# A change to a kernel

A Trainium2 kernel in raw Bass. Each change is traced through the code before it is run; then its result is given, and at the end why.

## The inputs

From the reference program:

~~~python
D_MODEL = 1024
BATCH = 1
SEQ = 512
DEPTH = 1
DEC_BATCH = 8
DEC_SEQ = 4
PAST_LEN = 4096
PAGE_SIZE = 128
H_A = 4
DV_A = D_MODEL // H_A
DK_A = DV_A // 2
CHUNK = 64
F_BIAS_LO = 3.0
F_BIAS_HI = 6.0
V_DIM = 128
H_B = D_MODEL // V_DIM
NOPE_DIM = 128
ROPE_DIM = 64
Q_LORA = 256
KV_LORA = 128
ROPE_THETA = 10000.0
Q_BLOCK = 128
SM_SCALE = (NOPE_DIM + ROPE_DIM) ** -0.5
D_FF = 2816
EPS = 1e-6
POOL_NUM = 5
POOL_DEN = 4
IN_SPLITS = (H_A * DK_A, H_A * DK_A, H_A * DV_A, H_A, H_A, H_A * DV_A, Q_LORA, KV_LORA, ROPE_DIM, D_MODEL, D_MODEL)
IN_COLS = 2 * H_A * DK_A + 2 * H_A * DV_A + 2 * H_A + Q_LORA + KV_LORA + ROPE_DIM + 2 * D_MODEL
kernel_name = "mlstm_mla_macaron_sandwich_step"
~~~

The reference program's inputs, by name, type and shape:

~~~text
x_prompt: float32 [1, 512, 1024]
x_sample: float32 [8, 4, 1024]
cache_kv_latent: float32 [1, 320, 128, 128]
cache_k_rope: float32 [1, 320, 128, 64]
state_mlstm_C: float32 [1, 8, 4, 256, 128]
state_mlstm_n: float32 [1, 8, 4, 128]
state_mlstm_m: float32 [1, 8, 4]
page_table: int32 [8, 32]
norm_ffn1_pre: float32 [1, 1024]
norm_ffn1_post: float32 [1, 1024]
w_ffn1_gu: float32 [1, 1024, 5632]
w_ffn1_down: float32 [1, 2816, 1024]
norm_mix_pre: float32 [1, 1024]
norm_mix_post: float32 [1, 1024]
w_in: float32 [1, 1024, 5576]
b_gates: float32 [1, 8]
w_uq: float32 [1, 256, 1536]
norm_q_lat: float32 [1, 256]
norm_kv_lat: float32 [1, 128]
w_uk: float32 [1, 128, 8, 128]
w_uv: float32 [1, 128, 8, 128]
norm_mlstm_h: float32 [1, 1024]
w_out: float32 [1, 1024, 1024]
norm_ffn2_pre: float32 [1, 1024]
norm_ffn2_post: float32 [1, 1024]
w_ffn2_gu: float32 [1, 1024, 5632]
w_ffn2_down: float32 [1, 2816, 1024]
~~~

## The kernel

This version passes the check below. Parts that the changes do not touch are left out, as marked.

~~~python
from contextlib import ExitStack
import concourse.bass as bass
from concourse import mybir
F32 = mybir.dt.float32
F32R = mybir.dt.float32r
I32 = mybir.dt.int32
ACT = mybir.ActivationFunctionType
ALU = mybir.AluOpType
AX = mybir.AxisListType
P = 128
D = 1024
KD = D // P
SEQ = 512
NB, TS = 8, 4
NS = NB * TS
T = SEQ + NS
# ... lines 17 to 20 left out
HB = 8
ROPE = 64
# ... lines 23 to 33 left out
SBUF_START, SBUF_END = 16512, 229344
UNIT = 11 * P
# ... lines 36 to 51 left out
K_ID, K_PERM, K_MT, K_MQ, K_COS, K_SIN, K_BM, K_SMQ, K_SEL, K_SMT, K_OH = (
# ... lines 53 to 88 left out
class Ring:
    def __init__(self, banks):
        self.banks, self.n, self.at = banks, 0, {}
# ... lines 92 to 101 left out
    def bank(self, name):
        return self.banks[self.at[name][0] % 2]
# ... lines 104 to 106 left out
    def filled(self, name, trip=0):
        return self.index(name, trip) + 1
    def taken(self, name, trip=0):
        return self.index(name, trip) + 1
def layer(nc, xT, w_gu1, w_dn1, w_in, w_out, w_gu2, w_dn2, w_pair, w_uv, vecs_d, consts_d, c0, m0_d, pages_d,
# ... lines 112 to 115 left out
    with ExitStack() as ctx:
        def sem(name):
            return ctx.enter_context(nc.semaphore(name))
        cursor = [SBUF_START]
        def size(shape):
            n = 4
            for s in shape[1:]:
                n *= s
            return (n + 31) // 32 * 32
        def at(name, shape, where, dt=F32):
            assert where + size(shape) <= SBUF_END, (name, where + size(shape) - SBUF_END)
            return nc.alloc_sbuf_tensor_at(name, shape, dt, offset=where)
        def put(name, shape, dt=F32):
            t = at(name, shape, cursor[0], dt)
            cursor[0] += size(shape)
            return t
        RAW_AT = cursor[0]
        raw = put("w_raw", [P, 2, UNIT])
        raw_r, raw_f = at("w_raw_r", [P, 2 * UNIT], RAW_AT, F32R), at("w_raw_f", [P, 2 * UNIT], RAW_AT)
        W_HI_AT = cursor[0]
        whi = put("w_hi", [P, 2, UNIT], F32R)
        W_LO_AT = cursor[0]
        wlo = put("w_lo", [P, 2, UNIT], F32R)
        w_pair1 = [at(f"w_pair1{i}", [P, 2 * QW], b + size([P, UNIT])) for i, b in enumerate((W_HI_AT, W_LO_AT))]
        GT_AT = cursor[0]
        gt = put("gt", [P, 2, T])
        SG_AT = cursor[0]
        sg = put("sg", [P, 2, T])
# ... lines 144 to 150 stand in the diff
        rt = put("rt", [P, T])
        rpre = put("rpre", [P, T])
        s2_lo = at("s2_lo", [P, QW], cursor[0], F32R)
        rpost = put("rpost", [P, T])
        s1_lo = at("s1_lo", [P, QW], cursor[0], F32R)
        tmp = put("tmp", [P, T])
# ... lines 157 to 160 left out
        X_AT = cursor[0]
        xhi = put("x_hi", [P, KD, T], F32R)
        XL_AT = cursor[0]
        xlo = put("x_lo", [P, KD, T], F32R)
        y_ffn = at("y_ffn", [P, KD, T], XL_AT)
        pair_w = at("pair_w", [P, 7, 2, QW], X_AT, F32R)
        pair_s = at("pair_s", [P, 3, QW], X_AT + size([P, 14 * QW]))
        assert X_AT + size([P, 17 * QW]) <= cursor[0]
        Z_AT = cursor[0]
# ... lines 170 to 178 left out
        W4LO_AT = cursor[0]
        w4lo = [at("w4_lo0", [P, KD // 2 * P], RT_AT, F32R), put("w4_lo1", [P, KD // 2 * P], F32R)]
        cursor[0] = Z_AT
        pg = [put("pg0", [P, 4, 4, PGW]), put("pg1", [P, 4, 4, PGW])]
        PG_END = cursor[0]
# ... lines 184 to 186 left out
        OL_AT = cursor[0]
        olat = put("olat", [P, HB, T])
        W_AT = cursor[0]
# ... lines 190 to 192 left out
        wp_odd = at("wp_odd", [P, 1024], cursor[0])
        probT = put("probT", [P, 2, SEQ])
        CQ_AT = cursor[0]
        cqlo = at("cq_lo", [P, 2, T], cursor[0], F32R)
# ... lines 197 to 207 stand in the diff
        ptab = put("ptab", [1, NB * NPG], I32)
        sst = put("sst", [P, 32])
# ... lines 210 to 212 left out
        OA_AT = cursor[0]
        o_acc = put("o_acc", [P, P])
        o_fin = put("o_fin", [P, P])
        qxs = at("qxs", [P, 3 * NS], OA_AT)
        rs1 = at("rs1", [P, NS], OA_AT + size([P, P]))
        rs2 = at("rs2", [P, NS], OA_AT + size([P, P]) + size([P, NS]))
        cursor[0] = OL_AT
        rowt = put("rowt", [4, 6, T])
        ifraw = put("ifraw", [4, 2, T])
        cursor[0] = W_AT
        rows = put("rows", [P, T])
        ckvraw = put("ckvraw", [P, T])
# ... lines 225 to 231 stand in the diff
        pt = put("pt", [P, NT, SEQ])
        hn = put("hn", [P, NT + 1, DV])
        st = put("st", [P, NB * 257])
        assert cursor[0] <= PG_END
        cursor[0] = W_AT
# ... lines 237 to 246 left out
        wuv = put("wuv", [P, HB * P])
        assert cursor[0] <= CQ_AT
        cursor[0] = CQ_AT
# ... lines 250 to 268 left out
        A = Ring([ctx.enter_context(nc.psum_tensor(f"bank_a{i}", [P, 512], F32)) for i in range(2)])
# ... lines 270 to 303 left out
        a_ready, a_read = sem("a_ready"), sem("a_read")
# ... lines 305 to 312 left out
        vchain, achain, pchain = sem("vchain"), sem("achain"), sem("pchain")
# ... lines 314 to 317 left out
        head0_landed = sem("head0_landed")
        hl_clear, hl_high, hl_split = sem("hl_clear"), sem("hl_high"), sem("hl_split")
# ... lines 320 to 326 stand in the diff
            sem("rtok_scaled"), sem("nmd_ready"), sem("e_ready"), sem("qpad_ready"), sem("akb_ready"))
        ss_ready, rs_ready, hs_ready = sem("ss_ready"), sem("rs_ready"), sem("hs_ready")
        st_landed, st_out = sem("st_landed"), sem("st_out")
        small_out = sem("small_out")
# ... lines 331 to 343 stand in the diff
            sem("sum_made"), sem("form_made"), sem("pair_hi"), sem("pair_split"), sem("pair_used"))
        first_kept, part_taken, gate_done = sem("first_kept"), sem("part_taken"), sem("gate_done")
# ... lines 346 to 353 left out
        cos, sin = consts[:, K_COS:K_COS + T], consts[:, K_SIN:K_SIN + T]
# ... lines 355 to 371 left out
        SQ_ADDED = dict(f1pre=0, f1post=8, mpre=14, mpost=26, f2pre=32, f2post=44)
# ... lines 373 to 377 left out
        def f32(ap):
            return ap.bitcast(F32)
# ... lines 380 to 470 left out
        HI_FIRST = [A11, A12, A22, S1, S2, S4, S3]
# ... lines 472 to 490 left out
        def _(sp):
# ... lines 492 to 542 left out
            def weight_stage(name, start=0):
# ... lines 544 to 557 left out
                lo = 1 if start else 0
# ... lines 559 to 580 left out
            def dense(n):
                for _ in range(n):
                    next(feed, None)
# ... lines 584 to 588 left out
            sp.dma_start(wp[:], w_pair[0]).then_inc(pair_landed[0], 16)
# ... lines 590 to 607 left out
            for p in range(HB // 2):
                dense(18)
                if p < 3:
                    sp.wait_ge(a_ready, A.filled(f"qls{p}"))
# ... lines 612 to 621 stand in the diff
            sp.dma_start(pm_out, sml[0:4, 49:50]).then_inc(small_out, 16)
            sp.dma_start(sm_out, sml[0:4, 56:64]).then_inc(small_out, 16)
# ... lines 624 to 633 left out
            for p in range(HB // 2):
                if p == 0:
                    dense(12)
                if p + 1 < HB // 2:
                    sp.wait_ge(a_ready, A.filled(f"ql{p}1"))
                    sp.dma_start(wp[:], w_pair[p + 1]).then_inc(pair_landed[0], 16)
# ... lines 640 to 652 left out
            sp.wait_ge(v_read, V.taken(f"o{HB - 1}"))
# ... lines 654 to 685 left out
            sp.dma_start(pC_out, pC[:]).then_inc(small_out, 16)
# ... lines 687 to 692 left out
                sp.dma_start(yT[:, 4 * j:4 * j + 4, HALF[0]], x[:, 4 * j:4 * j + 4, HALF[0]]).then_inc(x_out, 16)
            for j in range(4):
# ... lines 695 to 701 stand in the diff
                if A.earlier(name, trip) is not None:
                    pe.wait_ge(a_read, A.earlier(name, trip))
                return A.bank(name)
# ... lines 705 to 708 left out
            def unit(U, slot, G, pair, hi, lo, tiles, first, last, ready=None, ready_at=0):
# ... lines 710 to 712 left out
                for n, k in enumerate(tiles):
                    if ready is not None:
                        pe.wait_ge(ready, ready_at + n + 1)
                    for term, (w, v) in enumerate(((whi, hi), (whi, lo), (wlo, hi))):
# ... lines 717 to 760 left out
            def first_three(name, norm):
# ... lines 762 to 771 left out
                def step(j, s):
                    k, cols = steps[s]
                    hi, lo = tile_of(j, k)
# ... lines 775 to 1009 left out
            def dense(n):
                for _ in range(n):
                    next(feed, None)
# ... lines 1013 to 1029 left out
            pe.wait_ge(lat_ready, 1)
            blocks(bank_a("ct"), tiles_of(ckvT)).then_inc(a_ready, 1)
            nc.tensor.transpose(bank_a("cts")[0:NS, 0:P], ckvT[:, SEQ:T], ident).then_inc(a_ready, 1)
            dense(24)
            pe.wait_ge(cq_ready, 2)
            for p in range(HB // 2):
# ... lines 1036 to 1047 left out
                b = bank_a(f"qls{p}")
# ... lines 1049 to 1055 left out
            blocks(bank_a("rw"), tiles_of(rows)).then_inc(a_ready, 1)
            four_times(bank_a("rws"), rows[:, SEQ:T]).then_inc(a_ready, 1)
            dense(48)
            def query(p, m):
                pe.wait_ge(wp_split, p + 1)
# ... lines 1061 to 1075 stand in the diff
                if p < HB // 2:
                    if h % 2 and late:
                        latent_queries(p)
                    else:
                        query(p, 2 * (h % 2) + late)
            def two_scores(h, i):
# ... lines 1082 to 1098 stand in the diff
                    .then_inc(a_ready, 1)
            def values(h, i):
# ... lines 1101 to 1167 left out
            pe.wait_ge(a_read, A.taken(f"qls{HB // 2 - 1}"))
            pe.wait_ge(qs_done, HB // 2)
# ... lines 1170 to 1175 left out
            for p in range(HB // 2):
                if p % 2 == 0:
                    sample_new(PER * (p // 2))
                for h in (2 * p, 2 * p + 1):
# ... lines 1180 to 1189 left out
                    next_query(h, 0)
# ... lines 1191 to 1197 left out
                    turn(h, 3)
                    values(h, 2)
# ... lines 1200 to 1208 stand in the diff
            def head_first(h):
                if h:
# ... lines 1211 to 1214 left out
                nc.tensor.matmul(bank_a(f"bm{h}")[:, 0:SEQ], sel_hl[:, h, :], rows_hl[:],
                                 start=True, stop=True).then_inc(a_ready, 1)
                b = bank_a(f"bs{h}")
                nc.tensor.matmul(b[:, 0:NS], sel[:, h, :], rows2[0:4, SEQ:T], start=True, stop=True)
                nc.tensor.matmul(b[:, NS:72], sel[:, h, :], sml[0:4, 0:40], start=True, stop=True).then_inc(a_ready, 1)
            def head_keys(h):
                k = qk[:, h % 2, 1, :]
                blocks(bank_a(f"kt{h}"), tiles_of(k)).then_inc(a_ready, 1)
                four_times(bank_a(f"kts{h}"), k[:, SEQ:T]).then_inc(a_ready, 1)
# ... lines 1224 to 1272 left out
            def head_out(h):
# ... lines 1274 to 1278 left out
                blocks(bank_a(f"hs{h}"), [hn[:, NT, a * P:(a + 1) * P] for a in range(2)]).then_inc(a_ready, 1)
# ... lines 1280 to 1308 left out
            pe.wait_ge(v_read, V.taken(f"o{HB - 1}"))
# ... lines 1310 to 1383 left out
        def _(act):
            own = [0]
            def link(ins):
                own[0] += 1
                ins.then_inc(achain, 1)
                act.wait_ge(achain, own[0])
# ... lines 1390 to 1448 left out
            def inverse_half(name, out, width, a):
                act.wait_ge(a_ready, A.filled(f"{name}{a}"))
# ... lines 1451 to 1453 left out
            def inverse_root(name, out, width):
                for a in range(2):
                    act.wait_ge(a_ready, A.filled(f"{name}{a}"))
# ... lines 1457 to 1487 left out
            def pair_weight_hi(s, n):
                hi, _ = pair_weight(s, n)
# ... lines 1490 to 1607 left out
            def down(name, norm):
                u0, q = STAGE[name][0], DN_STAGE[name]
                def form_hi(n):
                    hi, _, raw_ = h_form(n)
# ... lines 1612 to 1615 left out
                    nc.scalar.activation(hi, raw_, ACT.Copy).then_inc(hf_hi, 1)
# ... lines 1617 to 1694 left out
            def take_values(h, a):
                act.wait_ge(vt_ready, 2 * h + a + 1)
                if h >= 2:
                    act.wait_ge(a_ready, A.filled(f"hs{h - 2}"))
# ... lines 1699 to 1714 left out
            def dense(n):
                for _ in range(n):
                    next(feed, None)
# ... lines 1718 to 1721 left out
            for n, src in enumerate((ckvraw[:], cq[:, 0, :], cq[:, 1, :])):
                nc.scalar.activation(lsq[:, n, :], src, ACT.Square).then_inc(lat_sq, 1)
            dense(24)
            for name, out, width in (("lat", rt, P), ("latq", rpost, 2 * P)):
                inverse_root(name, out, width)
            dense(24)
            act.wait_ge(row_abs, 1)
            link(nc.scalar.activation(rowt[:, 1, :], rowt[:, 1, :], ACT.Exp, scale=-1.0))
# ... lines 1730 to 1736 stand in the diff
            act.wait_ge(a_ready, A.filled("cts"))
            nc.scalar.activation(ckvtok[0:NS, NT, :], A.bank("cts")[0:NS, 0:P], ACT.Copy).then_inc(a_read, 1)
            act.wait_ge(cq_ready, 2)
            nc.scalar.activation(cqhi[:, :, 0:SEQ], cq[:, :, 0:SEQ], ACT.Copy).then_inc(cq_hi, 1)
            dense(24)
            for p in range(HB // 2):
                act.wait_ge(a_ready, A.filled(f"qs{p}"))
# ... lines 1744 to 1747 left out
                act.wait_ge(a_ready, A.filled(f"qls{p}"))
# ... lines 1749 to 1758 left out
            for i, at_col in ((0, 50), (1, 48)):
                half = slice(i * SEQ // 2, (i + 1) * SEQ // 2)
# ... lines 1761 to 1764 left out
            act.wait_ge(a_ready, A.filled("rw"))
            nc.scalar.activation(rtok[:, 0:NT, :], A.bank("rw")[:].rearrange("p (i n) -> p i n", i=NT)[:, :, 0:96],
                                 ACT.Copy).then_inc(a_read, 1)
            act.wait_ge(a_ready, A.filled("rws"))
            nc.scalar.activation(rtok[:, NT, :], A.bank("rws")[:, 0:96], ACT.Copy).then_inc(a_read, 1)
            def split_pair(p):
# ... lines 1771 to 1789 stand in the diff
                    if h % 2 and late:
# ... lines 1791 to 1796 stand in the diff
                act.wait_ge(a_ready, A.filled(f"sc{h}{i}"))
                nc.scalar.activation(piece(i), A.bank(f"sc{h}{i}")[:, 0:(i + 1) * P], ACT.Copy).then_inc(a_read, 1)
            def expo(h, i):
                act.wait_ge(mx_ready, 4 * h + i + 1)
                nc.scalar.activation(piece(i), piece(i), ACT.Exp, scale=SM,
                                     bias=sst[:, 4 + i:5 + i], accum_out=sst[:, 8 + i:9 + i]).then_inc(ex_ready, 1)
            def turned(h, i):
                act.wait_ge(a_ready, A.filled(f"tr{h}{i}"))
# ... lines 1805 to 1818 left out
            def sample_turned(m):
# ... lines 1820 to 1823 left out
                    nc.scalar.activation(probT[0:NS, m % 2, 0:P], o_bank[0:NS, 0:P], ACT.Copy).then_inc(turn_read, 1)
                else:
# ... lines 1826 to 1831 stand in the diff
            for m in range(3):
                query(0, m)
# ... lines 1834 to 1836 left out
            for p in range(HB // 2):
                if p % 2 == 0:
                    sample_new(PER * (p // 2))
                for h in (2 * p, 2 * p + 1):
# ... lines 1841 to 1850 left out
                    if h == HB - 1:
# ... lines 1852 to 1854 left out
                        nc.scalar.activation(rows_hl[0:4, :], rows2[0:4, 0:SEQ], ACT.Copy).then_inc(hl_high, 1)
                    if h % 2 == 0 and p + 1 < HB // 2:
# ... lines 1857 to 1862 left out
                    next_query(h, 0)
                    dense(13)
                    turned(h, 2)
                    sample_exp(m1)
# ... lines 1867 to 1875 stand in the diff
                if h:
                    act.wait_ge(a_read, A.taken(f"hs{h - 1}"))
                nc.scalar.activation(nmb[:], A.bank(f"bm{h}")[:], ACT.Copy).then_inc(a_read, 1)
                act.wait_ge(a_ready, A.filled(f"bs{h}"))
                if h:
                    act.wait_ge(a_read, A.taken(f"u{h - 1}{NB - 1}"))
                nc.scalar.activation(smp[:], A.bank(f"bs{h}")[:, 0:72], ACT.Copy).then_inc(a_read, 1)
            def head_keys(h):
                act.wait_ge(a_ready, A.filled(f"kt{h}"))
# ... lines 1885 to 1892 left out
                act.wait_ge(a_ready, A.filled(f"kts{h}"))
# ... lines 1894 to 1961 left out
            for m in range(KD):
                if m != 1:
                    next_unit("out", m // 4, m % 4 if m else 1, n)
                if m == 0:
                    act.wait_ge(a_ready, A.filled(f"u{HA - 1}{NB - 1}"))
# ... lines 1967 to 1989 left out
        def _(dve):
            own = [0]
            def link(ins):
                own[0] += 1
                ins.then_inc(vchain, 1)
                dve.wait_ge(vchain, own[0])
            def loop_link(trip, per, k, ins):
                ins.then_inc(vchain, 1)
                dve.wait_ge(vchain, trip * per + (own[0] + k))
            def lo_part(U, slot, tiles):
                dve.wait_ge(w_hi, U + 1)
                nc.vector.tensor_tensor(wlo[:, slot, 0:tiles * P], raw[:, slot, 0:tiles * P],
                                        f32(whi[:, slot, 0:tiles * P]), ALU.subtract).then_inc(w_split, 1)
            def lo_of_first(name, j):
# ... lines 2004 to 2010 left out
                hi, out = (w3hi[:], w3lo[:]) if j == 0 else (whi[:, j - 2, 0:KD * P], wlo[:, j - 2, 0:KD * P])
                nc.vector.tensor_tensor(out, raw[:, j % 2, 0:KD * P], f32(hi), ALU.subtract).then_inc(w_split, 1)
            def take_raw(name, n):
                dve.wait_ge(w_used, STAGE[name][0] + 1)
                nc.vector.tensor_copy(halves(tmp[:]), acc[0 if name == "in" else 1][:, :, 0:HT]).then_inc(raw_read, 1)
# ... lines 2016 to 2029 left out
            def add_half(norm, m, a):
                first, n_ = BY_HALF[norm]
                n, at_ = SQ_ADDED[norm] + m, first + n_ * a + m - KD + n_
                dve.wait_ge(half_squared, at_ + 1)
                dve.wait_ge(sq_added, SQ_ADDED[norm] + KD - n_)
                if at_ > first:
                    dve.wait_ge(half_added, at_)
                nc.vector.tensor_tensor(accq[:, HALF[a]], accq[:, HALF[a]], sq[:, n % 2, HALF[a]], ALU.add)\
                    .then_inc(half_added, 1)
            def norm_in(norm, gain, fresh=None):
                name = dict(f1pre="gu1", mpre="in", f2pre="gu2")[norm]
                steps = STEPS[norm]
                def add_step(s):
                    k, cols = steps[s]
                    dve.wait_ge(vchain, own[0])
                    nc.vector.tensor_tensor(x[:, k, cols], x[:, k, cols], tmp[:, cols], ALU.add).then_inc(x_new, 1)
                if norm == "f2pre":
                    lo_of_first(name, 1)
                for s in range(len(steps) + 1):
                    new = s < len(steps) and fresh is not None
                    if new:
# ... lines 2051 to 2058 left out
                        nc.vector.tensor_tensor(tmp[:, cols], y[:, k, cols], rpost[:, cols], ALU.mult).then_inc(vchain, 1)
# ... lines 2060 to 2063 left out
                    if s:
# ... lines 2065 to 2067 left out
                        nc.vector.scalar_tensor_tensor(out=xlo[:, k, cols], in0=x[:, k, cols],
                                                       scalar=vecs[:, gain + k:gain + k + 1], in1=f32(xhi[:, k, cols]),
                                                       op0=ALU.mult, op1=ALU.subtract).then_inc(x_split, 1)
# ... lines 2071 to 2089 left out
            def pair_lo_part(name, s, n):
                g = NP * GU_STAGE[name] + s
                hi, lo = pair_weight(s, n)
                dve.wait_ge(pair_hi, 7 * g + n + 1)
                nc.vector.tensor_tensor(lo, pair_form(s, n), f32(hi), ALU.subtract).then_inc(pair_split, 1)
            def pair_sum(name, s, n):
# ... lines 2096 to 2108 left out
                else:
                    if s >= 2:
                        dve.wait_ge(pair_split, 7 * (g - 1) + S3 + 1)
                    nc.vector.tensor_tensor(pair_form(s, S3), a11, a21, ALU.subtract).then_inc(sum_made, 1)
            def pair_difference(name, s, n):
                g = NP * GU_STAGE[name] + s
                a11, a12, _, _ = pair_halves(s)
                if n == S2:
# ... lines 2117 to 2120 left out
                    nc.vector.tensor_tensor(pair_form(s, S2), pair_form(s, S1), a11, ALU.subtract).then_inc(form_made, 1)
                else:
                    dve.wait_ge(sum_made, 2 * g + 2)
                    dve.wait_ge(form_made, 2 * g + 1)
                    nc.vector.tensor_tensor(pair_form(s, S4), a12, pair_form(s, S2), ALU.subtract).then_inc(form_made, 1)
            def split_h_lo(q, i):
                k = DIRECT[i]
                dve.wait_ge(h_hi_done, KC * q + i + 1)
                nc.vector.tensor_tensor(hlo[:, k, :], hid[:, k, :], f32(hhi[:, k, :]), ALU.subtract).then_inc(h_ready, 1)
            def x_forms(q, gain):
# ... lines 2131 to 2139 left out
                nc.vector.tensor_tensor(xf_raw[:, 4, :, :], b12, b11, ALU.subtract).then_inc(x_summed, 1)
                yield
                nc.vector.tensor_tensor(xf_raw[:, 6, :, :], b22, b12, ALU.subtract).then_inc(x_summed, 1)
                yield
                dve.wait_ge(x_summed, 2 * q + 1)
                nc.vector.tensor_tensor(xf_raw[:, 2, :, :], b22, xf_raw[:, 4, :, :], ALU.subtract).then_inc(x_formed, 1)
                yield
                dve.wait_ge(x_formed, 2 * q + 1)
                nc.vector.tensor_tensor(xf_raw[:, 10, :, :], b21, xf_raw[:, 2, :, :], ALU.subtract).then_inc(x_formed, 1)
# ... lines 2149 to 2161 left out
            def gate_up(name, norm, gain):
# ... lines 2163 to 2207 left out
                nc.vector.tensor_tensor(tmp[:], tmp[:], rpre[:], ALU.mult).then_inc(acc_read, 1)
# ... lines 2209 to 2284 left out
            def down(name, norm):
# ... lines 2286 to 2291 left out
                def form(i):
# ... lines 2293 to 2298 left out
                    nc.vector.tensor_tensor(out, a, b, ALU.subtract).then_inc(hf_made, 1)
                def form_lo(n):
                    hi, lo, raw_ = h_form(n)
                    dve.wait_ge(hf_made, 4 * (q + 1))
                    dve.wait_ge(hf_hi, 7 * q + [A11, S1, S2, A12, S4, S3, A22].index(n) + 1)
                    nc.vector.tensor_tensor(lo, raw_, f32(hi), ALU.subtract).then_inc(hf_split, 1)
# ... lines 2305 to 2313 left out
                def block_lo_part(p, n):
                    g = 4 * q + p
                    at_ = (HI_FIRST if p else [A11, A12, A22, S1, S2, S4, S3]).index(n)
                    dve.wait_ge(dn_made, 4 * g + 4)
                    dve.wait_ge(dn_hi, 7 * g + at_ + 1)
# ... lines 2319 to 2458 left out
            def dense(n):
                for _ in range(n):
                    next(feed, None)
# ... lines 2462 to 2466 left out
            nc.vector.tensor_tensor(cq[:, 0, :], tmp[:], rpre[:], ALU.mult).then_inc(d_read, 2)
# ... lines 2468 to 2478 left out
            nc.vector.memset(qrope_s[ROPE:P, 0, :, :], 0.0).then_inc(qrope_clear, 1)
# ... lines 2480 to 2482 left out
            nc.vector.scalar_tensor_tensor(out=ckvT[:], in0=ckvraw[:], scalar=vecs[:, V_CKV:V_CKV + 1], in1=rt[:],
                                           op0=ALU.mult, op1=ALU.mult).then_inc(lat_ready, 1)
# ... lines 2485 to 2488 left out
            for k in range(2):
                nc.vector.scalar_tensor_tensor(out=cq[:, k, :], in0=cq[:, k, :], scalar=vecs[:, V_CQ + k:V_CQ + k + 1],
                                               in1=rpost[:], op0=ALU.mult, op1=ALU.mult).then_inc(cq_ready, 1)
            dve.wait_ge(c_landed, 32)
            dve.wait_ge(d_read, 4)
            for b in range(2):
                mine, other = slice(b * ROPE // 2, (b + 1) * ROPE // 2), slice((1 - b) * ROPE // 2, (2 - b) * ROPE // 2)
                nc.vector.tensor_tensor(tmp[other, :], kraw[mine, :], sin[mine, :], ALU.mult)
            link(nc.vector.tensor_tensor(krT[0:ROPE, :], kraw[0:ROPE, :], cos[0:ROPE, :], ALU.mult))
            nc.vector.tensor_tensor(krT[0:ROPE, :], krT[0:ROPE, :], tmp[0:ROPE, :], ALU.subtract).then_inc(kr_half, 2)
# ... lines 2499 to 2507 left out
            bs, lfs = by_req(bb[:, SEQ:T]), by_req(lf[:, SEQ:T])
# ... lines 2509 to 2515 left out
            for p in range(HB // 2):
                dense(18)
                dve.wait_ge(v_ready, V.filled(f"rots{p}"))
                if p:
                    dve.wait_ge(qs_done, p)
                nc.vector.tensor_tensor(rs1[:], V.bank(f"rots{p}")[:, 0:NS], sin[:, SEQ:T], ALU.mult).then_inc(v_read, 1)
# ... lines 2522 to 2543 left out
            nc.vector.tensor_tensor(bs, cs, ms[:, :, TS - 1:TS].to_broadcast([4, NB, TS]), ALU.subtract)
            nc.vector.tensor_tensor(by_req(lf[:, 0:NS]), m0.to_broadcast([4, NB, TS]), ms, ALU.subtract)
            nc.vector.tensor_tensor(lf[:, NS:NS + NB].rearrange("p (b t) -> p b t", t=1), m0, ms[:, :, TS - 1:TS],
                                    ALU.subtract).then_inc(row_sums, 1)
            dve.wait_ge(cq_hi, 1)
            dve.wait_ge(a_ready, A.filled(f"qs{HB // 2 - 1}"))
            nc.vector.tensor_tensor(cqlo[:, :, 0:SEQ], cq[:, :, 0:SEQ], f32(cqhi[:, :, 0:SEQ]), ALU.subtract)\
# ... lines 2551 to 2556 left out
            def split_pair(p):
# ... lines 2558 to 2563 stand in the diff
                for b in range(4):
# ... lines 2565 to 2575 stand in the diff
                dve.wait_ge(a_read, A.taken(f"sc{h}{i}"))
                d = piece(i)[:, i * P:(i + 1) * P]
                link(nc.vector.tensor_tensor(d, d, mask_qk, ALU.add))
                link(nc.vector.reduce_max(sst[:, i:i + 1], piece(i), AX.X))
                nc.vector.tensor_scalar(sst[:, 4 + i:5 + i], sst[:, i:i + 1], -SM, None, ALU.mult).then_inc(mx_ready, 1)
            def normalise(h, i):
                dve.wait_ge(ex_ready, 4 * h + i + 1)
                link(nc.vector.reciprocal(sst[:, 12 + i:13 + i], sst[:, 8 + i:9 + i]))
                nc.vector.tensor_scalar(piece(i), piece(i), sst[:, 12 + i:13 + i], None, ALU.mult).then_inc(pr_ready, 1)
            def take_output(h):
                dve.wait_ge(v_ready, V.filled(f"o{h}"))
                nc.vector.tensor_copy(olat[:, h, 0:SEQ], V.bank(f"o{h}")[:]).then_inc(v_read, 1)
# ... lines 2588 to 2602 left out
            def sample_sum(m):
# ... lines 2604 to 2619 left out
                if m % PER == PER - 1:
                    dve.wait_ge(l_ready, m - g)
                    link(nc.vector.reciprocal(sm_inv[:, g:g + 1], sm_l[:, m:m + 1]))
                    dve.wait_ge(o_read, o_filled(m))
                    nc.vector.tensor_scalar(o_fin[:], o_acc[:], sm_inv[:, g:g + 1], None, ALU.mult).then_inc(of_ready, 1)
            def sample_finish(g):
                dve.wait_ge(o_ready, o_filled(PER * g + PER - 1) + 1)
                b = SEQ + 4 * TS * g
                nc.vector.tensor_copy(olat[:, :, b:b + 4 * TS].rearrange("p h (j t) -> p j h t", j=4),
                                      o_bank[:, 0:P].rearrange("p (j h t) -> p j h t", j=4, h=HB)).then_inc(o_read, 1)
            def sample_new(m):
                sample_highest(m)
# ... lines 2632 to 2641 stand in the diff
                    sample_new(PER * (p // 2))
                for h in (2 * p, 2 * p + 1):
# ... lines 2644 to 2647 left out
                    if h == HB - 1:
                        dve.wait_ge(a_ready, A.filled(f"q{HB // 2 - 1}2"))
# ... lines 2650 to 2655 left out
                    if h % 2 == 0 and p + 1 < HB // 2:
# ... lines 2657 to 2661 left out
                    sample_sum(m0)
                    sample_highest(m1)
# ... lines 2664 to 2677 stand in the diff
            def head_first(h):
                dve.wait_ge(a_read, A.taken(f"bm{h}"))
# ... lines 2680 to 2683 left out
                dve.wait_ge(a_read, A.taken(f"bs{h}"))
# ... lines 2685 to 2687 left out
                link(nc.vector.tensor_tensor(qi[:], qk[:, h % 2, 0, SEQ:T], smp[:, NS:2 * NS], ALU.mult))
                nc.vector.tensor_tensor(qpad[:], own_req, qi[:].rearrange("p (o t) -> p o t", o=1)
                                        .to_broadcast([P, NB, NS]), ALU.mult).then_inc(qpad_ready, 1)
            def head_weights(h, j):
                dve.wait_ge(e_ready, 6 * h + j + 1)
                if j < NT:
                    dve.wait_ge(v_ready, V.filled(f"s{h}{j}"))
# ... lines 2695 to 2698 left out
                else:
                    dve.wait_ge(v_ready, V.filled(f"ss{h}"))
# ... lines 2701 to 2707 left out
            def take_middle(h):
                dve.wait_ge(v_ready, V.filled(f"cm{h}"))
# ... lines 2710 to 2723 left out
            def head_divide(h, i):
# ... lines 2725 to 2727 left out
                dve.wait_ge(v_ready, V.filled(name))
# ... lines 2729 to 2736 left out
            def head_update(h, r_):
                s = st[:, r_ * 257:(r_ + 1) * 257]
                ring, ready, read = (A, a_ready, a_read) if r_ % 4 >= 2 else (V, v_ready, v_read)
                dve.wait_ge(ready, ring.filled(f"u{h}{r_}"))
# ... lines 2741 to 2748 left out
            def head_out(h):
                g = gl1[:, h % 2, :, :]
                dve.wait_ge(g1_landed[h % 2], 16 * (h // 2 + 1))
                for a in range(2):
# ... lines 2753 to 2755 left out
                    dve.wait_ge(v_ready, V.filled(f"h{h}{a}"))
# ... lines 2757 to 2762 left out
                dve.wait_ge(a_ready, A.filled(f"hs{h}"))
                for a in range(2):
                    k = 2 * h + a
                    for i in range(2):
                        at_ = a * P + 16 * i
# ... lines 2768 to 2774 left out
            def outputs(k):
# ... lines 2776 to 2781 left out
                for a in range(2):
                    h_ = slice(a * HT, (a + 1) * HT)
                    dve.wait_ge(v_ready, V.filled(f"y{k}{a}"))
# ... lines 2785 to 2791 left out
            def split_merged(k):
                dve.wait_ge(xhi_done, X_SPLIT["out"] + k + 1)
                nc.vector.tensor_tensor(xlo[:, k, :], olat[:, k, :], f32(xhi[:, k, :]), ALU.subtract).then_inc(x_split, 1)
            for h in range(HA):
# ... lines 2796 to 2824 left out
                dve.wait_ge(v_ready, V.filled(f"pc{h}"))
# ... lines 2826 to 2938 left out
def constants():
# ... lines 2940 to 2953 left out
    own = np.repeat(np.eye(NB, dtype=np.float32), TS, axis=1)
# ... lines 2955 to 2964 left out
def kernel(**inputs):
# ... lines 2966 to 2991 left out
    for at, name, n in ((V_F1PRE, "norm_ffn1_pre", 8), (V_F1POST, "norm_ffn1_post", 8), (V_MPRE, "norm_mix_pre", 8),
                        (V_MPOST, "norm_mix_post", 8), (V_F2PRE, "norm_ffn2_pre", 8),
                        (V_F2POST, "norm_ffn2_post", 8), (V_HN, "norm_mlstm_h", 8), (V_CQ, "norm_q_lat", 2),
                        (V_CKV, "norm_kv_lat", 1)):
# ... lines 2996 to 3017 left out
    for name, v in feeds:
        v = np.ascontiguousarray(v)
        arrays[f"in_{name}"] = v
        args.append(nc.dram_tensor(f"in_{name}", v.shape, mybir.dt.from_np(v.dtype), kind="ExternalInput").ap())
    for name, shape in outs:
        args.append(nc.dram_tensor(f"out_{name}", shape, F32, kind="ExternalOutput").ap())
# ... lines 3024 to 3033 left out
~~~

## The check

Each version is built for the chip and then run in the instruction-level simulator with its race detector on. The run must end, and the outputs must be finite and agree with the reference within bounds. A version can fail by a data race, a semaphore race, a deadlock, NaN or inf, wrong values, a read of memory that it has not written, or a refusal by the build. The simulator fills memory that was never written with NaN and refuses most reads of bytes that still belong to an earlier tile.

## Change 1, to the kernel above

~~~diff
--- before.py
+++ after.py
@@ -144,7 +144,10 @@
         w3hi, w3lo = at("w3_hi", [P, KD * P], SG_AT, F32R), at("w3_lo", [P, KD * P], GT_AT, F32R)
         SQ_AT = cursor[0]
         sq = put("sq", [P, 2, T])
-        wphi, cqhi = at("wp_hi", [P, 768], SG_AT, F32R), at("cq_hi", [P, 2, T], SQ_AT, F32R)
+        wp_hole = at("wp_hi", [P, 2, UNIT], W_HI_AT, F32R)
+        wphi = wp_hole[:, :, KD * P:UNIT]
+        cqhi = at("cq_hi", [P, 2, T], SQ_AT, F32R)
+        kvhi, krhi = (at(n, [P, SEQ], SG_AT + i * size([P, T]), F32R) for i, n in enumerate(("kv_hi", "kr_hi")))
         w_pair0 = at("w_pair0", [P, 2, 2 * QW], SQ_AT)
         accq = put("accq", [P, T])
         RT_AT = cursor[0]
@@ -197,11 +200,15 @@
         cq = put("cq", [P, 2, T])
         wplo = at("wp_lo", [P, 768], cursor[0], F32R)
         wp = put("wp", [P, 1024])
-        qn = put("qn", [P, 2, SEQ])
-        ql = put("ql", [P, 2, SEQ])
+        qn_at = [cursor[0], cursor[0] + size([P, 2, SEQ])]
+        qn = [at(f"qn{i}", [P, SEQ], qn_at[1 - i]) for i in range(2)]
+        qlhi = put("ql_hi", [P, 2, SEQ], F32R)
+        qllo = put("ql_lo", [P, 2, SEQ], F32R)
+        kvlo = at("kv_lo", [P, T], cursor[0], F32R)
         ckvT = put("ckvT", [P, T])
+        krlo = at("kr_lo", [P, T], cursor[0], F32R)
         krT = put("krT", [P, T])
-        qr_turned = put("qr_turned", [P, SEQ])
+        q_rope = [at("q_rope0", [P, SEQ], RT_AT, F32R), put("q_rope1", [P, SEQ], F32R)]
         ckvtok = put("ckvtok", [P, NT + 1, P])
         qlat_s = put("qlat_s", [P, NB, HT_T])
         qrope_s = put("qrope_s", [P, 2, NB, HT_T])
@@ -225,7 +232,7 @@
         kraw = put("kraw", [P, T])
         lsq = put("lsq", [P, 3, T])
         assert cursor[0] <= W_AT + size([P, 10 * P]) + 2 * size([P, 2, SEQ])
-        qrx, qr, rows2 = accq, rt, rpost
+        qrx, rows2 = accq, rpost
         cursor[0] = Z_AT
         qk = put("qk", [P, 2, 2, T])
         vtok = put("vtok", [P, 2, NT + 1, 257])
@@ -320,7 +327,7 @@
         cq_hi, cq_split, wp_hi, wp_split = sem("cq_hi"), sem("cq_split"), sem("wp_hi"), sem("wp_split")
         vt_ready, vt_read = sem("vt_ready"), sem("vt_read")
         lat_sq, lat_ready, cq_ready = sem("lat_sq"), sem("lat_ready"), sem("cq_ready")
-        kr_half, kr_ready = sem("kr_half"), sem("kr_ready")
+        kr_half = sem("kr_half")
         rows_clear, vtok_ones, qrope_clear = sem("rows_clear"), sem("vtok_ones"), sem("qrope_clear")
         row_abs, row_log, row_sums, row_exp = sem("row_abs"), sem("row_log"), sem("row_sums"), sem("row_exp")
         rtok_scaled, nmd_ready, e_ready, qpad_ready, akb_ready = (
@@ -331,13 +338,15 @@
         g1_landed, g2_landed, merged = ([sem(f"g1_landed{i}") for i in range(2)], [sem(f"g2_landed{i}") for i in range(2)],
                                         sem("merged"))
         pair_landed, qr_ready, qs_done = [sem(f"pair_landed{i}") for i in range(2)], sem("qr_ready"), sem("qs_done")
-        mx_ready, ex_ready, inv_ready, pr_ready = sem("mx_ready"), sem("ex_ready"), sem("inv_ready"), sem("pr_ready")
+        mx_ready, ex_ready, pr_ready = sem("mx_ready"), sem("ex_ready"), sem("pr_ready")
         ptab_landed, ptab_bounded, wuv_landed = sem("ptab_landed"), sem("ptab_bounded"), sem("wuv_landed")
         key_landed, lat_landed = ([[sem(f"{w}_landed{b}{q}") for q in range(4)] for b in range(2)] for w in ("key", "lat"))
         pg_used = sem("pg_used")
         s_ready, s_read, turn_ready, turn_read, o_ready, o_read = (
             sem("s_ready"), sem("s_read"), sem("turn_ready"), sem("turn_read"), sem("o_ready"), sem("o_read"))
         q_mid_ready, mid_ready = sem("q_mid_ready"), sem("mid_ready")
+        lat_out, keys_hi, kv_split = sem("lat_out"), sem("keys_hi"), sem("kv_split")
+        ql_hi_done, qr_rotated, qr_hi_done = sem("ql_hi_done"), sem("qr_rotated"), sem("qr_hi_done")
         sn_ready, l_ready, of_ready = sem("sn_ready"), sem("l_ready"), sem("of_ready")
         pair_raw = [sem(f"pair_raw{i}") for i in range(2)]
         sum_made, form_made, pair_hi, pair_split, pair_used = (
@@ -612,10 +621,10 @@
                     sp.dma_start((wp_odd if p % 2 else wp)[:], w_pair[(p + 2) % 4]).then_inc(pair_landed[p % 2], 16)
                 key_pages(sp, 1, p)
                 if p == 0:
-                    sp.wait_ge(kr_ready, 1)
+                    sp.wait_ge(kr_half, 2)
                     sp.wait_ge(lat_ready, 1)
-                    sp.dma_start(ckv_out, ckvT[:]).then_inc(small_out, 16)
-                    sp.dma_start(kr_out, krT[0:ROPE, :]).then_inc(small_out, 16)
+                    sp.dma_start(ckv_out, ckvT[:]).then_inc(lat_out, 16)
+                    sp.dma_start(kr_out, krT[0:ROPE, :]).then_inc(lat_out, 16)
                 dense(18)
             dense(24)
             sp.wait_ge(row_sums, 1)
@@ -695,7 +704,8 @@
                 sp.wait_ge(x_new, X_NEW["y"] + j + 1)
                 sp.dma_start(yT[:, 2 * j:2 * j + 2, HALF[1]], x[:, 2 * j:2 * j + 2, HALF[1]]).then_inc(x_out, 16)
             sp.wait_ge(x_out, 16 * 6)
-            sp.wait_ge(small_out, 16 * 5)
+            sp.wait_ge(small_out, 16 * 3)
+            sp.wait_ge(lat_out, 16 * 2)
         @block.tensor
         def _(pe):
             def bank_a(name, trip=0):
@@ -1061,15 +1071,15 @@
                 pe.wait_ge(cq_split, 1)
                 b = bank_a(f"q{p}{m}")
                 for k in range(2):
-                    at_ = slice(k * 384 + m * P, k * 384 + (m + 1) * P)
-                    for term, (w, v) in enumerate(((wphi, cqhi), (wphi, cqlo), (wplo, cqhi))):
-                        ins = nc.tensor.matmul(b[:], w[:, at_], v[:, k, 0:SEQ],
+                    hi, lo = wphi[:, k, m * P:(m + 1) * P], wplo[:, k * 384 + m * P:k * 384 + (m + 1) * P]
+                    for term, (w, v) in enumerate(((hi, cqhi), (hi, cqlo), (lo, cqhi))):
+                        ins = nc.tensor.matmul(b[:], w, v[:, k, 0:SEQ],
                                                start=k == 0 and term == 0, stop=k == 1 and term == 2)
                 ins.then_inc(a_ready, 1)
             def latent_queries(p):
                 pe.wait_ge(a_read, A.taken(f"q{p}2"))
                 for e in range(2):
-                    nc.tensor.matmul(bank_a(f"ql{p}{e}")[:], wp[:, 768 + e * P:768 + (e + 1) * P], qn[:, e, :],
+                    nc.tensor.matmul(bank_a(f"ql{p}{e}")[:], wp[:, 768 + e * P:768 + (e + 1) * P], qn[e][:],
                                      start=True, stop=True).then_inc(a_ready, 1)
             def next_query(h, late):
                 p = h // 2 + 1
@@ -1082,17 +1092,14 @@
                 if i == 0:
                     pe.wait_ge(a_read, A.taken(f"ql{h // 2}1"))
                     pe.wait_ge(qr_ready, h // 2 + 1)
-                    pe.wait_ge(kr_ready, 1)
-                bs = []
+                    pe.wait_ge(kv_split, 1)
+                hi, lo, rope = qlhi[:, h % 2, :], qllo[:, h % 2, :], q_rope[h % 2]
                 for c in (i, i + 1):
-                    n = (c + 1) * P
+                    q, n = slice(c * P, (c + 1) * P), (c + 1) * P
                     b = bank_a(f"sc{h}{c}")
-                    nc.tensor.matmul(b[:, 0:n], ql[:, h % 2, c * P:n], ckvT[:, 0:n], start=True, stop=False)
-                    bs.append((c, n, b))
-                for c, n, b in bs:
-                    g = slice(ROPE, P) if (h + c) % 2 else slice(0, ROPE)
-                    nc.tensor.matmul(b[:, 0:n], (qr_turned if c % 2 else qr)[g, c * P:n], krT[g, 0:n],
-                                     start=False, stop=True).then_inc(a_ready, 1)
+                    for term, (w, v) in enumerate(((hi, kvhi), (hi, kvlo), (lo, kvhi), (rope, krhi), (rope, krlo))):
+                        ins = nc.tensor.matmul(b[:, 0:n], w[:, q], v[:, 0:n], start=term == 0, stop=term == 4)
+                    ins.then_inc(a_ready, 1)
             def turn(h, i):
                 pe.wait_ge(pr_ready, 4 * h + i + 1)
                 blocks(bank_a(f"tr{h}{i}"), [pr[:, PR_AT[i] + j * P:PR_AT[i] + (j + 1) * P] for j in range(i + 1)])\
@@ -1200,9 +1207,13 @@
                     dense(18)
                     sample_turn(m1)
                     values(h, 3)
-                    dense(13)
-                    next_query(h, 1)
-                    dense(13)
+                    if h % 2:
+                        next_query(h, 1)
+                        dense(26)
+                    else:
+                        dense(13)
+                        next_query(h, 1)
+                        dense(13)
                     sample_values(m1)
             dense(16)
             sample_finish(1)
@@ -1730,7 +1741,10 @@
             nc.scalar.activation(rowt[:, 1, :], rowt[:, 1, :], ACT.Ln, bias=1.0).then_inc(row_log, 1)
             dense(48)
             act.wait_ge(kr_half, 2)
-            nc.scalar.activation(krT[ROPE:P, 0:SEQ], krT[0:ROPE, 0:SEQ], ACT.Copy).then_inc(kr_ready, 1)
+            nc.scalar.activation(krhi[0:ROPE, :], krT[0:ROPE, 0:SEQ], ACT.Copy)
+            nc.scalar.activation(krhi[ROPE:P, :], krT[0:ROPE, 0:SEQ], ACT.Copy).then_inc(keys_hi, 1)
+            act.wait_ge(lat_ready, 1)
+            nc.scalar.activation(kvhi[:], ckvT[:, 0:SEQ], ACT.Copy).then_inc(keys_hi, 1)
             act.wait_ge(a_ready, A.filled("ct"))
             nc.scalar.activation(ckvtok[:, 0:NT, :], A.bank("ct")[:].rearrange("p (i n) -> p i n", i=NT), ACT.Copy)\
                 .then_inc(a_read, 1)
@@ -1771,19 +1785,19 @@
                 act.wait_ge(pair_landed[0], 16 * (3 + p))
                 if p:
                     act.wait_ge(a_ready, A.filled(f"q{p - 1}2"))
-                nc.scalar.activation(wphi[:], wp[:, 0:768], ACT.Copy).then_inc(wp_hi, 1)
+                nc.scalar.activation(wphi, wp[:, 0:768].rearrange("p (k n) -> p k n", k=2), ACT.Copy).then_inc(wp_hi, 1)
             split_pair(0)
             dense(48)
             def query(p, m):
                 act.wait_ge(a_ready, A.filled(f"q{p}{m}"))
                 if m == 2 and p:
                     act.wait_ge(qr_ready, p)
-                out = qrx[:, 0:SEQ] if m == 2 else qn[:, m, :]
+                out = qrx[:, 0:SEQ] if m == 2 else qn[m][:]
                 nc.scalar.activation(out, A.bank(f"q{p}{m}")[:], ACT.Copy).then_inc(a_read, 1)
             def latent_queries(p):
+                act.wait_ge(a_ready, A.filled(f"ql{p}1"))
                 for e in range(2):
-                    act.wait_ge(a_ready, A.filled(f"ql{p}{e}"))
-                    nc.scalar.activation(ql[:, e, :], A.bank(f"ql{p}{e}")[:], ACT.Copy).then_inc(a_read, 1)
+                    nc.scalar.activation(qlhi[:, e, :], A.bank(f"ql{p}{e}")[:], ACT.Copy).then_inc(ql_hi_done, 1)
             def next_query(h, late):
                 p = h // 2 + 1
                 if p < HB // 2:
@@ -1791,6 +1805,10 @@
                         latent_queries(p)
                     else:
                         query(p, 2 * (h % 2) + late)
+            def rope_high(p):
+                act.wait_ge(qr_rotated, p + 1)
+                nc.scalar.activation(q_rope[0][0:ROPE, :], qrx[0:ROPE, 0:SEQ], ACT.Copy)
+                nc.scalar.activation(q_rope[1][ROPE:P, :], qrx[ROPE:P, 0:SEQ], ACT.Copy).then_inc(qr_hi_done, 1)
             def piece(i):
                 return pr[:, PR_AT[i]:PR_AT[i] + (i + 1) * P]
             def take(h, i):
@@ -1826,6 +1844,8 @@
                     nc.scalar.activation(probT[:, m % 2, :], o_bank, ACT.Copy).then_inc(turn_read, 1)
             def sample_new(m):
                 sample_exp(m)
+                if m == 0:
+                    rope_high(0)
                 dense(12)
                 sample_turned(m)
                 dense(6)
@@ -1867,9 +1887,16 @@
                     turned(h, 3)
                     dense(18)
                     sample_turned(m1)
-                    dense(13)
-                    next_query(h, 1)
-                    dense(13)
+                    if h % 2:
+                        next_query(h, 1)
+                        dense(4)
+                        if h < HB - 1:
+                            rope_high(h // 2 + 1)
+                        dense(22)
+                    else:
+                        dense(13)
+                        next_query(h, 1)
+                        dense(13)
             dense(16)
             def head_first(h):
                 act.wait_ge(a_ready, A.filled(f"bm{h}"))
@@ -2558,6 +2585,15 @@
                 dve.wait_ge(wp_hi, p + 1)
                 nc.vector.tensor_tensor(wplo[:], wp[:, 0:768], f32(wphi[:]), ALU.subtract).then_inc(wp_split, 1)
             split_pair(0)
+            def split_keys():
+                dve.wait_ge(lat_out, 32)
+                dve.wait_ge(a_ready, A.filled("cts"))
+                dve.wait_ge(keys_hi, 2)
+                low = slice(0, ROPE)
+                nc.vector.tensor_tensor(krlo[ROPE:P, 0:SEQ], krT[low, 0:SEQ], f32(krhi[low, :]), ALU.subtract)
+                nc.vector.tensor_tensor(krlo[low, 0:SEQ], krT[low, 0:SEQ], f32(krhi[low, :]), ALU.subtract)
+                nc.vector.tensor_tensor(kvlo[:, 0:SEQ], ckvT[:, 0:SEQ], f32(kvhi[:]), ALU.subtract).then_inc(kv_split, 1)
+            split_keys()
             dense(48)
             def turn_rope(p):
                 dve.wait_ge(a_read, A.taken(f"q{p}2"))
@@ -2565,11 +2601,20 @@
                     mine, other = slice(32 * b, 32 * b + 32), slice(32 * (b ^ 1), 32 * (b ^ 1) + 32)
                     nc.vector.tensor_tensor(tmp[other, 0:SEQ], qrx[mine, 0:SEQ], sin[mine, 0:SEQ], ALU.mult)
             def rotate(p):
-                link(nc.vector.tensor_tensor(qr[:, 0:SEQ], qrx[:, 0:SEQ], cos[:, 0:SEQ], ALU.mult))
+                q = qrx[:, 0:SEQ]
+                link(nc.vector.tensor_tensor(q, q, cos[:, 0:SEQ], ALU.mult))
+                nc.vector.tensor_tensor(q, q, tmp[:, 0:SEQ], ALU.subtract).then_inc(qr_rotated, 1)
+            def rope_low(p):
+                dve.wait_ge(qr_hi_done, p + 1)
                 low, high = slice(0, ROPE), slice(ROPE, P)
-                nc.vector.tensor_tensor(qr_turned[high, :], qr[low, 0:SEQ], tmp[low, 0:SEQ], ALU.subtract)
-                link(nc.vector.tensor_tensor(qr_turned[low, :], qr[high, 0:SEQ], tmp[high, 0:SEQ], ALU.subtract))
-                nc.vector.tensor_tensor(qr[:, 0:SEQ], qr[:, 0:SEQ], tmp[:, 0:SEQ], ALU.subtract).then_inc(qr_ready, 1)
+                nc.vector.tensor_tensor(q_rope[0][high, :], qrx[low, 0:SEQ], f32(q_rope[0][low, :]), ALU.subtract)
+                nc.vector.tensor_tensor(q_rope[1][low, :], qrx[high, 0:SEQ], f32(q_rope[1][high, :]), ALU.subtract)\
+                    .then_inc(qr_ready, 1)
+            def latent_low(p):
+                for e in range(2):
+                    dve.wait_ge(ql_hi_done, 2 * p + e + 1)
+                    nc.vector.tensor_tensor(qllo[:, e, :], A.bank(f"ql{p}{e}")[:], f32(qlhi[:, e, :]), ALU.subtract)\
+                        .then_inc(a_read, 1)
             def piece(i):
                 return pr[:, PR_AT[i]:PR_AT[i] + (i + 1) * P]
             def highest(h, i):
@@ -2632,10 +2677,12 @@
                 if m:
                     sample_finish(0)
                 else:
-                    rotate(0)
+                    rope_low(0)
                 dense(18)
                 sample_sum(m)
             turn_rope(0)
+            rotate(0)
+            latent_low(0)
             dense(12)
             for p in range(HB // 2):
                 if p % 2 == 0:
@@ -2664,14 +2711,20 @@
                     if h % 2 and p + 1 < HB // 2:
                         turn_rope(p + 1)
                     dense(18)
-                    take_output(h)
                     if h % 2 and p + 1 < HB // 2:
                         rotate(p + 1)
+                    take_output(h)
                     if h == HB - 1:
                         dve.wait_ge(hl_high, 1)
                         nc.vector.tensor_tensor(rows_hl[32:36, :], rows2[0:4, 0:SEQ], f32(rows_hl[0:4, :]), ALU.subtract)\
                             .then_inc(hl_split, 1)
-                    dense(26)
+                    if h % 2 and p + 1 < HB // 2:
+                        dense(4)
+                        latent_low(p + 1)
+                        rope_low(p + 1)
+                        dense(22)
+                    else:
+                        dense(26)
                     sample_sum(m1)
             dense(16)
             sample_finish(1)
~~~

### Trace

**Step 1, the hunks in order.**
- Layout: `wphi` moves from `SG_AT` into columns 1024 to 1407 of both `whi` slots. `kvhi` and `krhi` take `SG_AT`. `qn` becomes two tiles laid over `qlhi`/`qllo`. `kvlo` and `krlo` are laid over `ckvT` and `krT`. `q_rope` replaces `qr` and `qr_turned`.
- Semaphores: `kr_ready` and `inv_ready` go. `lat_out`, `keys_hi`, `kv_split`, `ql_hi_done`, `qr_rotated` and `qr_hi_done` come.
- SP: the two latent outputs count on `lat_out`, and the end waits are split.
- PE: query weights are indexed per `k`, scores become five matmuls, and `next_query(h, 1)` moves before `dense(26)` on odd heads.
- ACT: high parts of keys, latent queries and rope; the dense calls are regrouped.
- DVE: `split_keys`, in-place `rotate`, `rope_low`, `latent_low`; the order is moved.

**Step 2, space.** The old `qn` and `ql` were 4096 bytes each, and `qlhi` and `qllo` are the same. `q_rope1` equals `qr_turned` at 2048 bytes. `kvlo` and `krlo` use `at`, so the cursor does not grow. `kvhi` covers bytes 0 to 2047 and `krhi` 2176 to 4223 of `sg`, which has 4352.

**Step 3, the hole for `wphi`.** Units of eight tiles use `0:KD * P`, columns 0 to 1023, and the hole holds 384 columns per slot, 768 in all. Matmul slices at `m = 2` reach column 383, inside the hole. Which units the dense feed loads at that time is left out; the printed "in" and "gu" widths are `KD * P`.

**Step 4, shapes around `wphi`.** ACT writes `[P, 2, 384]` from `wp` rearranged to the same shape. DVE keeps `tensor_tensor(wplo[:], wp[:, 0:768], f32(wphi[:]), ALU.subtract)`: output and first input are `[P, 768]`, the second input is `[P, 2, 384]`. Is that legal? Each operand walks 768 elements per partition, and the order agrees: element `k * 384 + n` on both sides. The Trainium skill's SBUF page describes an operand as a start address with step and count pairs of its own, so the engine can execute it. Whether the builder insists on equal shapes is not printed. This stays an open risk of refusal.

**Step 5, the overlap of `qn` and the split latents.** `qn[0]` sits at `qn_at[1]`, which is `qllo[:, 0, :]`; `qn[1]` is `qlhi[:, 0, :]`. ACT now waits for `A.filled(f"ql{p}1")` before writing `qlhi[:, 0]`, so both matmuls have read `qn`. DVE writes `qllo[:, 0]` after `ql_hi_done >= 2p + 1`, later still. In the other direction, `query(p + 1, 0)` runs on the even head and overwrites `qllo[:, 0]`, which that head's own scores read. ACT waits for `q{p+1}0`, issued by PE in `next_query(h, 0)`; matmuls complete in program order. If the four scores of `h` precede it, the order holds. The lines placing `two_scores(h, 2)` are left out, but PE turns and takes values for pieces 2 and 3 just after. The odd head reads index 1, which no `qn` touches.

**Step 6, `a_read` now counted by two engines.** The ql banks are released by DVE, the others around them by ACT. Can an ACT increment stand in for a missing DVE one? The next A fill after ql is `sc{h}0`, behind `pe.wait_ge(a_read, A.taken(f"ql{h // 2}1"))`, so ACT has no later bank to release. Before ql, ACT's `turned(h, 3)` precedes `latent_queries` on the same queue, and DVE waits for `ql_hi_done`. The count is ordered. ACT and DVE are never in one bank together, because DVE takes bank `e` only after ACT's copy of `e`.

**Step 7, the keys split in place.** `krlo[low]` overwrites `krT[low]`. The first subtraction, into `krlo[ROPE:P]`, reads `krT[low]` before that; the second reads and writes the same elements. Both run in order on DVE, a write after a read, and nothing reads a fresh result. Outside readers: the DMAs are closed by `lat_out` 32, the transposes by `A.filled("cts")`, ACT's copies by `keys_hi` 2. Only columns 0 to 511 change, so the sample columns survive. Both inputs start at partition 0, so the quadrant hazard does not arise.

**Step 8, output counts.** `small_out` keeps pm, sm and pC: 48. `lat_out` gets two DMAs: 32. DVE's wait needs SP at `p == 0`, where `kr_half` and `lat_ready` are both met by earlier DVE work. No cycle appears.

**Step 9, rope.** `rotate(0)` now writes `qrx` in place directly after `turn_rope(0)` reads it. That is again a same-engine write after read; the link covers the product and, earlier in the queue, `tmp`. `qr_rotated` 1 releases ACT's `rope_high(0)`, `qr_hi_done` 1 releases `rope_low(0)`, and `qr_ready` 1 the scores. The next `query(p, 2)` waits for `qr_ready` p before overwriting `qrx`. `q_rope[0]` holds high then low rows, `q_rope[1]` low then high; `krhi` repeats the high part and `krlo` the low part in both halves, so the products sum to the full value. The inputs of each `rope_low` instruction share a start partition.

**Step 10, waiting cycles on an odd head.** Take `h = 1`. DVE does `turn_rope(1)`, `dense(18)`, `rotate(1)`, `take_output(1)`, `dense(4)`, `latent_low(1)`, `rope_low(1)`. ACT does `latent_queries(1)`, `dense(4)`, `rope_high(1)`, which needs only `rotate(1)`. PE issues the latent matmuls after `values(h, 3)`, and its dense items follow without waiting on rope. Putting `rotate` before `take_output` lets ACT go on. On `h = 7` no call waits; ACT still takes 4 + 22 = 26 against DVE's 26.

**Step 11, early use of `SG_AT`.** `w3hi` shares it. ACT writes `kvhi` only after `lat_ready`, hence after the input projections that feed `ckvraw`, and after several dense blocks. The writes initialise every column the scores read, up to 512. The rest of the feed is left out, so no use of `sg` there can be shown.

**Step 12, weighing.** No printed line shows a race, cycle or unwritten read. The riskiest new access is the overlay of `qn` on the split latents, closed by ACT's wait on `ql{p}1` and the PE order. The remaining doubt is the unequal shapes in `split_pair`, a possible refusal that the printed lines do not establish. The forecast is a pass, with a build refusal as the main alternative.

Verdict before the run: it passes the check (chance of passing: 60 in 100).

### Result

The version failed with a data race.

~~~text
RaceCondition: Single-core race (core 0)
WRITE(accq_66) without proper synchronization with prior op READ(accq_66) which is DVE instruction #636, but this WRITE is only synchronized with DVE instructions through #629.
Prior Instruction I-18532 : DVE TensorTensor wait:S[a_read]>=25 out=[dt.float32@tmp_72_set+17408:[[544, 32], [1, 512]]] in=[dt.float32@accq_66_set:[[544, 32], [1, 512]], dt.float32@consts_94_set+1056:[[2472, 32], [1, 512]]] op=AluOpType.mult 
Current Instruction I-18536 : DVE TensorTensor out=[dt.float32@accq_66_set:[[544, 128], [1, 512]]] in=[dt.float32@accq_66_set:[[544, 128], [1, 512]], dt.float32@consts_94_set+512:[[2472, 128], [1, 512]]] op=AluOpType.mult  update:S[vchain]++1
~~~

## Trying a fix

`accq_66` is `qrx`. The prior line, #636, is `turn_rope` at `b = 0`: it reads rows 0 to 31 and writes `tmp` from 17408 / 544 = row 32. The current line, I-18536, is the first product of `rotate`, four instructions later, writing all 128 rows in place. It is known to follow DVE completions only through #629. The old product wrote `qr`; the new `q, q` destination set the race off. Step 9 took queue order for enough, but its link comes after the product. The repair must count completion of the fourth read before that write: one `link` after the loop serves both calls. `split_keys` has the same slip: its first subtraction reads `krT[low]`, which the second overwrites through `krlo`. That takes a link too.

~~~diff
--- before.py
+++ after.py
@@ -2591,5 +2591,5 @@
                 dve.wait_ge(keys_hi, 2)
                 low = slice(0, ROPE)
-                nc.vector.tensor_tensor(krlo[ROPE:P, 0:SEQ], krT[low, 0:SEQ], f32(krhi[low, :]), ALU.subtract)
+                link(nc.vector.tensor_tensor(krlo[ROPE:P, 0:SEQ], krT[low, 0:SEQ], f32(krhi[low, :]), ALU.subtract))
                 nc.vector.tensor_tensor(krlo[low, 0:SEQ], krT[low, 0:SEQ], f32(krhi[low, :]), ALU.subtract)
                 nc.vector.tensor_tensor(kvlo[:, 0:SEQ], ckvT[:, 0:SEQ], f32(kvhi[:]), ALU.subtract).then_inc(kv_split, 1)
@@ -2600,5 +2600,6 @@
                 for b in range(4):
                     mine, other = slice(32 * b, 32 * b + 32), slice(32 * (b ^ 1), 32 * (b ^ 1) + 32)
-                    nc.vector.tensor_tensor(tmp[other, 0:SEQ], qrx[mine, 0:SEQ], sin[mine, 0:SEQ], ALU.mult)
+                    ins = nc.vector.tensor_tensor(tmp[other, 0:SEQ], qrx[mine, 0:SEQ], sin[mine, 0:SEQ], ALU.mult)
+                link(ins)
             def rotate(p):
                 q = qrx[:, 0:SEQ]
~~~

The link after the fourth read lets `rotate` write `qrx` only once all four reads are complete, and the other link does the same for `krT`. Each adds one increment to `vchain` and one to `own[0]`, so later waits shift with it, and no space is used. Each waits only on an earlier DVE instruction, so no cycle arises. What remains is a second fault in the later heads or the left-out feed, hidden by this early stop. Chance of passing: 77 in 100.

The patched version passed the check.

The passing run confirms the link after `turn_rope`'s loop. It cures the reported fault; the patched version was not run on a chip. For the reported pair, which a chip likely holds in order anyway, the link adds the order that the check counts and likely little else. The link in `split_keys` was not tested alone and may be more order than needed: "That takes a link too" was not shown, since the first run went past those earlier DVE lines unreported. Given up: each `dense(18)` before `rotate` now starts after `turn_rope`'s reads complete.

## Why change 1 failed

The rule that decides the case comes from the message: for this pair, the checker did not count program order on DVE as ordering a write after a read. Before the change the product's output was `rt`, and `qrx` was next overwritten by ACT, behind `qr_ready`.

On a chip this pair is likely harmless. By the Vector page's model of held instructions, the fourth product reads from quadrant 3 and writes from quadrant 2, while the cos product starts both in quadrant 0. It is therefore held until every earlier Vector instruction has finished. The checker does not credit this. For later `p`, `dense(18)` intervenes and was not run to a report.

The trace in hindsight. Step 9 met the faulty lines and closed them wrongly: "That is again a same-engine write after read; the link covers the product". Queue order on DVE was taken as completion order without a stated rule. The printed change from `qr[:, 0:SEQ]` to `q` as output, with `turn_rope(0)` directly above `rotate(0)` and no wait between, showed the gap before the run. Step 12's "No printed line shows a race" was false for the same reason, and its "riskiest new access" pointed at the overlay of `qn` instead of the in-place product.

Step 7 closed `split_keys` by the same argument: the second subtraction overwrites `krT[low]` through `krlo`, with no semaphore after the first one's read. The first run did not report that pair, and the patched version links it. The second subtraction starts its output in another quadrant, so the Vector page's model holds it; why the checker did not report it is not shown.

Step 4's open question about unequal shapes is settled: the patched version keeps that operand and builds.

To carry over. When a change moves a Vector instruction's output onto bytes that earlier Vector instructions read, in place or by an overlay, look before the write for a semaphore wait that counts the completion of those reads, directly or through another engine, or for an explicit drain. For the reported pair the checker did not take queue order for one, and a link placed after the write does not help. The unreported pair in `split_keys` shows that not every such pair is reported.
